# Completion tracking for the two last-group weight loads of each feed-forward, and scratch space for the memory row squares

A Trainium2 kernel in raw Bass, reviewed for correctness before it was run.

## The reference

~~~python
import jax, jax.numpy as jnp
from jax import lax
import numpy as np
D_MODEL = 1024
BATCH = 1
SEQ = 256
DEPTH = 2
HEAD_DIM = 64
MOBA_HEADS = 8
MOBA_BLOCK = 256
MOBA_TOPK = 3
MOBA_Q_CHUNK = 32
FOX_HEADS = 8
FOX_Q_BLOCK = 128
POOL_WINDOWS = (2, 4, 8, 16)
POOL_GROUP = 128
POOL_WIDTH = POOL_GROUP * len(POOL_WINDOWS)
MEM_HEADS = 4
MEM_HEAD_DIM = 128
MEM_LEN = 256
ROPE_THETA = 500000.0
ROT_DIM = HEAD_DIM // 4
N_BRANCH = 4
BRANCH_WIDTH = 512
D_FF = 2816
RMS_EPS = 1e-6
NEG_INF = -1e30
MOBA_WIDTH = MOBA_HEADS * HEAD_DIM
FOX_WIDTH = FOX_HEADS * HEAD_DIM
MEM_WIDTH = MEM_HEADS * MEM_HEAD_DIM
IN_SIZES = (3 * MOBA_WIDTH, 3 * FOX_WIDTH, FOX_HEADS, POOL_WIDTH, MEM_WIDTH, N_BRANCH * D_MODEL)
IN_SPLITS = tuple(sum(IN_SIZES[:i + 1]) for i in range(len(IN_SIZES) - 1))
D_IN = sum(IN_SIZES)
kernel_name = 'hybrid_moba_pool_fox_memory_macaron'
def rms_norm(x, gain):
    x32 = x.astype(jnp.float32)
    y = x32 * lax.rsqrt(jnp.mean(x32 * x32, axis=-1, keepdims=True) + RMS_EPS)
    return (y * gain.astype(jnp.float32)).astype(x.dtype)
def swiglu(h, w_in, w_out):
    g, u = jnp.split(h @ w_in, 2, axis=-1)
    return (jax.nn.silu(g) * u) @ w_out
def to_heads(t, n, d):
    b, s, _ = t.shape
    return t.reshape(b, s, n, d).transpose(0, 2, 1, 3)
def from_heads(t):
    b, n, s, d = t.shape
    return t.transpose(0, 2, 1, 3).reshape(b, s, n * d)
def split_qkv(t, n, d):
    b, s, _ = t.shape
    t = t.reshape(b, s, 3, n, d)
    return (t[:, :, 0].transpose(0, 2, 1, 3), t[:, :, 1].transpose(0, 2, 1, 3),
            t[:, :, 2].transpose(0, 2, 1, 3))
def partial_rotary(x, positions):
    half = ROT_DIM // 2
    inv_freq = jnp.power(ROPE_THETA, -jnp.arange(half, dtype=jnp.float32) * (2.0 / ROT_DIM))
    ang = positions.astype(jnp.float32)[:, None, :, None] * inv_freq
    cos = jnp.cos(ang).astype(x.dtype)
    sin = jnp.sin(ang).astype(x.dtype)
    x1 = x[..., :half]
    x2 = x[..., half:ROT_DIM]
    return jnp.concatenate([x1 * cos - x2 * sin, x2 * cos + x1 * sin, x[..., ROT_DIM:]], axis=-1)
def moba_attention(q, k, v):
    b, h, s, d = q.shape
    n_blk = -(-s // MOBA_BLOCK)
    s_pad = n_blk * MOBA_BLOCK
    pad = ((0, 0), (0, 0), (0, s_pad - s), (0, 0))
    q, k, v = (jnp.pad(t, pad) for t in (q, k, v))
    kb = k.reshape(b, h, n_blk, MOBA_BLOCK, d)
    vb = v.reshape(b, h, n_blk, MOBA_BLOCK, d)
    k_mean = jnp.mean(kb.astype(jnp.float32), axis=3)
    n_sel = min(MOBA_TOPK, n_blk)
    n_chunk = s_pad // MOBA_Q_CHUNK
    qc = q.reshape(b, h, n_chunk, MOBA_Q_CHUNK, d).transpose(2, 0, 1, 3, 4)
    b_idx = jnp.arange(b)[:, None, None, None]
    h_idx = jnp.arange(h)[None, :, None, None]
    scale = d ** -0.5
    def chunk(args):
        q_i, c_i = args
        start = c_i * MOBA_Q_CHUNK
        blk = start // MOBA_BLOCK
        q_pos = start + jnp.arange(MOBA_Q_CHUNK)
        gate = jnp.einsum('bhqd,bhnd->bhqn', q_i.astype(jnp.float32), k_mean)
        gate = jnp.where(jnp.arange(n_blk) < blk, gate, NEG_INF)
        _, sel = lax.top_k(gate, n_sel)
        valid = sel < blk
        k_sel = kb[b_idx, h_idx, sel]
        v_sel = vb[b_idx, h_idx, sel]
        s_sel = jnp.einsum('bhqd,bhqkld->bhqkl', q_i, k_sel).astype(jnp.float32) * scale
        s_sel = jnp.where(valid[..., None], s_sel, NEG_INF)
        s_sel = s_sel.reshape(b, h, MOBA_Q_CHUNK, n_sel * MOBA_BLOCK)
        k_own = lax.dynamic_index_in_dim(kb, blk, axis=2, keepdims=False)
        v_own = lax.dynamic_index_in_dim(vb, blk, axis=2, keepdims=False)
        s_own = jnp.einsum('bhqd,bhld->bhql', q_i, k_own).astype(jnp.float32) * scale
        k_pos = blk * MOBA_BLOCK + jnp.arange(MOBA_BLOCK)
        s_own = jnp.where(k_pos[None, :] <= q_pos[:, None], s_own, NEG_INF)
        p = jax.nn.softmax(jnp.concatenate([s_sel, s_own], axis=-1), axis=-1).astype(v.dtype)
        p_sel = p[..., :n_sel * MOBA_BLOCK].reshape(b, h, MOBA_Q_CHUNK, n_sel, MOBA_BLOCK)
        p_own = p[..., n_sel * MOBA_BLOCK:]
        return (jnp.einsum('bhqkl,bhqkld->bhqd', p_sel, v_sel)
                + jnp.einsum('bhql,bhld->bhqd', p_own, v_own))
    out = lax.map(chunk, (qc, jnp.arange(n_chunk)))
    out = out.transpose(1, 2, 0, 3, 4).reshape(b, h, s_pad, d)
    return out[:, :, :s]
def forgetting_attention(q, k, v, log_f):
    b, h, s, d = q.shape
    c = jnp.cumsum(log_f, axis=-1)
    n_blk = s // FOX_Q_BLOCK
    qb = q.reshape(b, h, n_blk, FOX_Q_BLOCK, d).transpose(2, 0, 1, 3, 4)
    cb = c.reshape(b, h, n_blk, FOX_Q_BLOCK).transpose(2, 0, 1, 3)
    k_pos = jnp.arange(s)
    scale = d ** -0.5
    def block(args):
        q_i, c_i, i = args
        q_pos = i * FOX_Q_BLOCK + jnp.arange(FOX_Q_BLOCK)
        logits = (jnp.einsum('bhqd,bhkd->bhqk', q_i, k).astype(jnp.float32) * scale
                  + (c_i[..., None] - c[:, :, None, :]))
        logits = jnp.where(k_pos[None, :] <= q_pos[:, None], logits, NEG_INF)
        p = jax.nn.softmax(logits, axis=-1).astype(v.dtype)
        return jnp.einsum('bhqk,bhkd->bhqd', p, v)
    out = lax.map(block, (qb, cb, jnp.arange(n_blk)))
    return out.transpose(1, 2, 0, 3, 4).reshape(b, h, s, d)
def multiscale_pool(u, pool_mix, pool_scale):
    b, s, _ = u.shape
    ug = u.reshape(b, s, len(POOL_WINDOWS), POOL_GROUP)
    csum = jnp.cumsum(ug.astype(jnp.float32), axis=1)
    t = jnp.arange(s)
    means = []
    for g, w in enumerate(POOL_WINDOWS):
        cg = csum[:, :, g]
        prev = jnp.pad(cg, ((0, 0), (w, 0), (0, 0)))[:, :s]
        cnt = jnp.minimum(t + 1, w).astype(jnp.float32)[None, :, None]
        means.append((cg - prev) / cnt)
    pooled = (jnp.stack(means, axis=2) - ug.astype(jnp.float32)).astype(u.dtype)
    mixed = jnp.einsum('bsgc,gce->bsge', pooled, pool_mix)
    return mixed.reshape(b, s, POOL_WIDTH) * pool_scale
def memory_cross_attention(q_flat, mem, norm_gain, w_kv, q_gain, k_gain):
    q = rms_norm(to_heads(q_flat, MEM_HEADS, MEM_HEAD_DIM), q_gain)
    k_m, v_m = jnp.split(rms_norm(mem, norm_gain) @ w_kv, 2, axis=-1)
    k_m = rms_norm(to_heads(k_m, MEM_HEADS, MEM_HEAD_DIM), k_gain)
    v_m = to_heads(v_m, MEM_HEADS, MEM_HEAD_DIM)
    logits = jnp.einsum('bhqd,bhmd->bhqm', q, k_m).astype(jnp.float32) * (MEM_HEAD_DIM ** -0.5)
    p = jax.nn.softmax(logits, axis=-1).astype(v_m.dtype)
    return from_heads(jnp.einsum('bhqm,bhmd->bhqd', p, v_m))
def hybrid_mixer(h, mem, positions, w_in, b_forget, moba_q_gain, moba_k_gain,
                 fox_q_gain, fox_k_gain, norm_mem, w_mem_kv, mem_q_gain, mem_k_gain,
                 pool_mix, pool_scale, w_branch, w_out):
    b, s, _ = h.shape
    proj = h @ w_in
    moba_qkv, fox_qkv, fox_f, pool_u, mem_q, gate_logits = jnp.split(proj, IN_SPLITS, axis=-1)
    q_a, k_a, v_a = split_qkv(moba_qkv, MOBA_HEADS, HEAD_DIM)
    q_a = partial_rotary(rms_norm(q_a, moba_q_gain), positions)
    k_a = partial_rotary(rms_norm(k_a, moba_k_gain), positions)
    o_a = from_heads(moba_attention(q_a, k_a, v_a))
    o_b = multiscale_pool(pool_u, pool_mix, pool_scale)
    q_c, k_c, v_c = split_qkv(fox_qkv, FOX_HEADS, HEAD_DIM)
    log_f = jax.nn.log_sigmoid((fox_f + b_forget).astype(jnp.float32)).transpose(0, 2, 1)
    o_c = from_heads(forgetting_attention(rms_norm(q_c, fox_q_gain), rms_norm(k_c, fox_k_gain),
                                          v_c, log_f))
    o_m = memory_cross_attention(mem_q, mem, norm_mem, w_mem_kv, mem_q_gain, mem_k_gain)
    branches = jnp.stack([o_a, o_b, o_c, o_m], axis=2)
    y = jnp.einsum('bsnc,ncd->bsnd', branches, w_branch)
    gates = jax.nn.sigmoid(gate_logits.reshape(b, s, N_BRANCH, D_MODEL))
    return jnp.sum(gates * y, axis=2) @ w_out
def setup_inputs(seed: int = 0) -> dict:
    key = jax.random.key(seed)
    ks = jax.random.split(key, 26)
    f32 = jnp.float32
    def dense(k, shape, fan_in):
        return jax.random.normal(k, shape, f32) * (fan_in ** -0.5)
    def gain(k, shape):
        return 1.0 + 0.05 * jax.random.normal(k, shape, f32)
    x = jax.random.normal(ks[0], (BATCH, SEQ, D_MODEL), f32)
    mem = jax.random.normal(ks[1], (BATCH, MEM_LEN, D_MODEL), f32)
    offsets = jax.random.randint(ks[2], (BATCH, 1), 0, 1024, dtype=jnp.int32)
    positions = offsets + jnp.arange(SEQ, dtype=jnp.int32)[None, :]
    L = DEPTH
    return {
        'x': x,
        'mem': mem,
        'positions': positions,
        'norm_ffn1': gain(ks[3], (L, D_MODEL)),
        'w_ffn1_in': dense(ks[4], (L, D_MODEL, 2 * D_FF), D_MODEL),
        'w_ffn1_out': dense(ks[5], (L, D_FF, D_MODEL), D_FF),
        'norm_mix': gain(ks[6], (L, D_MODEL)),
        'w_in': dense(ks[7], (L, D_MODEL, D_IN), D_MODEL),
        'b_forget': jax.random.uniform(ks[8], (L, FOX_HEADS), f32, 1.0, 5.0),
        'moba_q_gain': gain(ks[9], (L, HEAD_DIM)),
        'moba_k_gain': gain(ks[10], (L, HEAD_DIM)),
        'fox_q_gain': gain(ks[11], (L, HEAD_DIM)),
        'fox_k_gain': gain(ks[12], (L, HEAD_DIM)),
        'norm_mem': gain(ks[13], (L, D_MODEL)),
        'w_mem_kv': dense(ks[14], (L, D_MODEL, 2 * MEM_WIDTH), D_MODEL),
        'mem_q_gain': gain(ks[15], (L, MEM_HEAD_DIM)),
        'mem_k_gain': gain(ks[16], (L, MEM_HEAD_DIM)),
        'pool_mix': dense(ks[17], (L, len(POOL_WINDOWS), POOL_GROUP, POOL_GROUP), POOL_GROUP),
        'pool_scale': gain(ks[18], (L, POOL_WIDTH)),
        'w_branch': dense(ks[19], (L, N_BRANCH, BRANCH_WIDTH, D_MODEL), BRANCH_WIDTH),
        'w_out': dense(ks[20], (L, D_MODEL, D_MODEL), D_MODEL),
        'norm_ffn2': gain(ks[21], (L, D_MODEL)),
        'w_ffn2_in': dense(ks[22], (L, D_MODEL, 2 * D_FF), D_MODEL),
        'w_ffn2_out': dense(ks[23], (L, D_FF, D_MODEL), D_FF),
    }
def reference(x, mem, positions, norm_ffn1, w_ffn1_in, w_ffn1_out, norm_mix, w_in, b_forget,
              moba_q_gain, moba_k_gain, fox_q_gain, fox_k_gain, norm_mem, w_mem_kv,
              mem_q_gain, mem_k_gain, pool_mix, pool_scale, w_branch, w_out,
              norm_ffn2, w_ffn2_in, w_ffn2_out):
    for l in range(DEPTH):
        x = x + 0.5 * swiglu(rms_norm(x, norm_ffn1[l]), w_ffn1_in[l], w_ffn1_out[l])
        x = x + hybrid_mixer(rms_norm(x, norm_mix[l]), mem, positions, w_in[l], b_forget[l],
                             moba_q_gain[l], moba_k_gain[l], fox_q_gain[l], fox_k_gain[l],
                             norm_mem[l], w_mem_kv[l], mem_q_gain[l], mem_k_gain[l],
                             pool_mix[l], pool_scale[l], w_branch[l], w_out[l])
        x = x + 0.5 * swiglu(rms_norm(x, norm_ffn2[l]), w_ffn2_in[l], w_ffn2_out[l])
    return x
_drawn_inputs = setup_inputs
def setup_inputs(seed=0):
    import zlib
    import numpy as np
    out = dict(_drawn_inputs(seed))
    spreads = {}
    factors = {'moba_q_gain': 8.0,
     'moba_k_gain': 8.0,
     'fox_q_gain': 5.616,
     'fox_k_gain': 6.667,
     'norm_mem': 8.0,
     'mem_q_gain': 8.0,
     'mem_k_gain': 8.0}
    for name, (base, spread) in spreads.items():
        noise = np.random.default_rng([zlib.crc32(name.encode()), seed]).standard_normal(out[name].shape)
        drawn = base * np.exp(spread * noise) if base else spread * noise
        out[name] = __import__('jax').numpy.asarray(drawn.astype(out[name].dtype))
    for name, factor in factors.items():
        out[name] = (out[name] * factor).astype(out[name].dtype)
    return out
~~~

## The kernel before

This version failed with a semaphore race:

~~~text
SemaphoreRace: Activation (I-8066) waits for semaphore $148 tail_ready >= 16, which can be met by SP (I-112) (incremented it to 16) and also by SP (I-115) (incremented it to 32): on hardware the wait may pass after either.
~~~

Parts that the change does not touch are left out, as marked.

~~~python
from contextlib import ExitStack
import numpy as np
import concourse.bass as bass
from concourse import mybir
F32 = mybir.dt.float32
F32R = mybir.dt.float32r
I32 = mybir.dt.int32
U16 = mybir.dt.uint16
ACT = mybir.ActivationFunctionType
ALU = mybir.AluOpType
AX = mybir.AxisListType
P = 128
DEPTH, SEQ, DM, DFF = 2, 256, 1024, 2816
NT = SEQ // P
KC = DM // P
FC = DFF // P
HD, NH = 64, 8
MHD, MH = 128, 4
BW, BC = 512, 4
EPS = 1e-6
WINDOWS = (2, 4, 8, 16)
NEG = -1e30
IN_F = 6 * NH * HD
IN_POOL = IN_F + NH
IN_MEMQ = IN_POOL + BW
IN_GATE = IN_MEMQ + BW
RAW, SLOTS = 4, 4
LO_ROW, GATE_ROW = 32, 40
LOADW, UNITW = 2048, 1024
FFN_STEPS = FC + FC // 2
GROUPS, GROUP = 6, 512
FFN1_0 = 0
MIX0 = FFN1_0 + FFN_STEPS
MIX = []
# ... lines 35 to 67 left out
STEPS = FFN2_0 + FFN_STEPS
UNITS = 2 * STEPS
assert STEPS % RAW == 0 and UNITS % SLOTS == 0
BLOCK_KIND, BLOCK_OF = {}, {}
# ... lines 72 to 75 left out
BY_ACT = ("mk", "mv", "va", "vc", "pu", "gate")
# ... lines 77 to 83 left out
START, MIDDLE, EARLY, END = range(4)
TASKS = {}
# ... lines 86 to 97 left out
_plan("qkT", 2, _step_of("vc", None, 1))
TASKS.setdefault(("ACT", _step_of("y", (1, 1)), END), []).append(("forget", None))
TASKS.setdefault(("DVE", _step_of("ka"), MIDDLE), []).append(("forget", None))
for t in range(NT):
    TASKS.setdefault(("DVE", _step_of("vc"), (MIDDLE, EARLY)[t]), []).append(("causal", t))
# ... lines 103 to 117 left out
SPLITS = ["pooled", "mixed", "o0", "o1", "o2", "z0", "z1"]
TURNED = ["z0", "z1"]
NORMED = ["mk", "qm", "qa", "ka", "qc", "kc"]
MEM, MOBA, FOX = range(3)
# ... lines 122 to 126 left out
def build(nc, x_d, mem_d, w1i_d, w1o_d, win_d, wkv_d, pmix_d, wbr_d, wout_d, w2i_d, w2o_d,
          gains_d, pos_d, const_d, freq_d, out_d):
    ctx = ExitStack()
    with ctx:
        def sb(name, shape, dt=F32, scope=ctx):
            return scope.enter_context(nc.sbuf_tensor(name, shape, dt))
# ... lines 133 to 137 left out
        NORM_AT, POOL_AT, HEAD_AT, FORGET_AT, MOBA_AT, N_GAINS = 0, 32, 36, 40, 41, 169
        MEMORY_AT = NORM_AT + 3 * KC
# ... lines 140 to 153 left out
        hss = sb("hss", [P, 16])
        mem_ss = sb("mem_ss", [P, NT])
        mx = sb("mx", [P, 8])
        nmx = sb("nmx", [P, 8])
        den = sb("den", [P, 2, 8])
        rden = sb("rden", [P, 8])
        x = sb("x", [P, NT, DM])
        memN = sb("memN", [P, KC, SEQ])
        hT_both = sb("hT", [P, KC, 2, SEQ], F32R)
        hT = [hT_both[:, :, part, :] for part in range(2)]
        raw = sb("raw", [P, RAW, LOADW])
        ring = [sb("ring_hi", [P, SLOTS, UNITW], F32R), sb("ring_lo", [P, SLOTS, UNITW], F32R)]
        with ExitStack() as ffn:
            act_hi = sb("act_hi", [P, FC, SEQ], F32R, ffn)
            act_lo = sb("act_lo", [P, FC, SEQ], F32R, ffn)
            planes = sb("planes", [P, 2 * NT * GROUP], U16, ffn)
        qk = sb("qk", [P, 2, NT, BW])
        vals = sb("vals", [P, 3, NT, BW])
        qkT_buf = sb("qkT", [P, 2, 2, BC, SEQ])
        probs = sb("probs", [P, 1536])
        pT = sb("pT", [P, 3, 512])
        kmem = sb("kmem", [P, NT, BW])
        gate = sb("gate", [P, 2, NT, BW])
        xn = gate[:, :, :, :].rearrange("p a t c -> p a (t c)")
        silu, prod = gate[:, 0], gate[:, 1]
        prodT = sb("prodT", [P, GROUP // P, SEQ])
        with ExitStack() as ffn:
            planes_T = sb("planes_T", [P, 2 * NT * GROUP], U16, ffn)
        brT = [[sb(f"brT{i}_{part}", [P, BC, SEQ], F32R) for part in ("hi", "lo")] for i in range(2)]
        with ExitStack() as early:
            memhT = [sb("memhT_hi", [P, KC, SEQ], F32R, early), sb("memhT_lo", [P, KC, SEQ], F32R, early)]
        pool_in = sb("pool_in", [P, 4, SEQ])
        flat = [vals[:, FOX], qk[:, 1]]
        mem_planes = gate[:, :, :, :].rearrange("p a t c -> p (a t c)").bitcast(U16).rearrange("p (h t c) -> p h t c", h=2, t=NT)
        sums_of = [a.rearrange("p t c -> p (t c)").rearrange("p (g n) -> p g n", g=4) for a in flat]
        forget = sb("forget", [P, NH, P + SEQ])
        mem_planes_T = forget[:, :, :].rearrange("p h s -> p (h s)")[:, 0:NT * DM].bitcast(U16).rearrange("p (h t k s) -> p h t k s", h=2, t=NT, k=KC)
        mem_scratch = forget[:, :, :].rearrange("p h s -> p (h s)")[:, NT * DM:(NT + 1) * DM]
        z = sb("z", [P, NT, DM])
        mk_squares = z[:, 0, :].rearrange("p (t c) -> p t c", t=NT)
        fz, fmin, fna, fe, fl, csum, negc = (qkT_buf[0:NH, FOX % 2, i // BC, i % BC, :] for i in range(7))
        negc_rows = nc.dram_tensor("negc_rows", [NH, SEQ], F32, kind="Internal").ap()
        rot = qkT_buf[:, MOBA % 2, 0, 0:2, :].rearrange("p c n -> p (c n)").rearrange("p (i t h d) -> p i t h d", i=4, t=NT, h=NH)
        psum = ctx.enter_context(nc.psum_tensor("psum", [P, 8, 512], F32))
        bank = [psum[:, i, :] for i in range(8)]
        def tally(name, per_layer, credit=0):
            return Tally(ctx.enter_context(nc.semaphore(name)), per_layer, credit)
        setup_loads = ctx.enter_context(nc.semaphore("setup_loads"))
        x_loaded = [ctx.enter_context(nc.semaphore(f"x_loaded{half}")) for half in range(2)]
        first_rows = [ctx.enter_context(nc.semaphore(f"first_rows{kc}")) for kc in range(2)]
        second_rows = ctx.enter_context(nc.semaphore("second_rows"))
        first_hi = ctx.enter_context(nc.semaphore("first_hi"))
        columns_turned = ctx.enter_context(nc.semaphore("columns_turned"))
        columns_hi = ctx.enter_context(nc.semaphore("columns_hi"))
        columns_ready = ctx.enter_context(nc.semaphore("columns_ready"))
        first_gains = ctx.enter_context(nc.semaphore("first_gains"))
        blank_ready = ctx.enter_context(nc.semaphore("blank_ready"))
        stored = ctx.enter_context(nc.semaphore("stored"))
        raw_ready = [tally(f"raw_ready{i}", 16 * STEPS // RAW) for i in range(RAW)]
        hi_done = tally("hi_done", UNITS)
        lo_done = tally("lo_done", UNITS, 2 * RAW)
        used = tally("used", UNITS, SLOTS)
        mem_loaded = [ctx.enter_context(nc.semaphore(f"mem_loaded{t}")) for t in range(NT)]
        ident_loaded = ctx.enter_context(nc.semaphore("ident_loaded"))
        gains_loaded = ctx.enter_context(nc.semaphore("gains_loaded"))
        mem_squares = ctx.enter_context(nc.semaphore("mem_squares"))
        mem_rows = ctx.enter_context(nc.semaphore("mem_rows"))
        mem_planes_ready = ctx.enter_context(nc.semaphore("mem_planes_ready"))
        mem_planes_turned = ctx.enter_context(nc.semaphore("mem_planes_turned"))
        memN_ready = ctx.enter_context(nc.semaphore("memN_ready"))
        memh_hi = tally("memh_hi", 4)
        memh_ready = tally("memh_ready", 4)
        ang_ready = ctx.enter_context(nc.semaphore("ang_ready"))
        trig_done = ctx.enter_context(nc.semaphore("trig_done"))
        x_ready = tally("x_ready", 12)
        sumsq = tally("sumsq", 12)
        rs_ready = tally("rs_ready", 2)
        xn_first = tally("xn_first", 2)
        xn_second = tally("xn_second", 2)
        xnT = tally("xnT", 4)
        x_turned = tally("x_turned", 8)
        roots_ready = tally("roots_ready", 2)
        h_hi = tally("h_hi", 12)
        h_ready = tally("h_ready", 12)
        silu_done = tally("silu_done", 2 * GROUPS)
        prod_done = tally("prod_done", 2 * GROUPS)
        prod_planes = tally("prod_planes", 2 * GROUPS)
        prod_turned = tally("prod_turned", 2 * 16 * GROUPS)
        prodT_ready = tally("prodT_ready", 2 * GROUPS)
        tail_ready = tally("tail_ready", 2 * 2 * 16)
        act_hi_done = tally("act_hi_done", 2 * GROUPS)
        act_ready = tally("act_ready", 2 * GROUPS)
        rows0_ready = tally("rows0_ready", 1)
        cells_ready = tally("cells_ready", 6)
        taken_act = tally("taken_act", sum(k in BY_ACT for k in BLOCK_KIND.values()))
        taken_dve = tally("taken_dve", sum(k not in BY_ACT for k in BLOCK_KIND.values()))
        norm_mk = tally("norm_mk", 1)
        rotated = tally("rotated", 2)
        squares = tally("squares", 2 * len(NORMED))
        qkT_ps = tally("qkT_ps", 3)
        qT_ready = tally("qT_ready", 3)
        kT_ready = tally("kT_ready", 3)
        scores_ready = tally("scores_ready", 6)
        max_ready = tally("max_ready", 6)
        probs_ready = tally("probs_ready", 6)
        pT_ps = tally("pT_ps", 6)
        pT_act = tally("pT_act", 6)
        pT_dve = tally("pT_dve", 6)
        pv_ready = tally("pv_ready", 6)
        exp_done = tally("exp_done", 6)
        fna_ready = tally("fna_ready", 1)
        fe_done = tally("fe_done", 1)
        fl_done = tally("fl_done", 1)
        negc_ready = tally("negc_ready", 1)
        negc_stored = tally("negc_stored", 16)
        forget_loaded = tally("forget_loaded", 32)
        forget_ready = tally("forget_ready", NT)
        growth_ready = ctx.enter_context(nc.semaphore("growth_ready"))
        pooled_ready = tally("pooled_ready", 2)
# ... lines 273 to 275 left out
        vlink = ctx.enter_context(nc.semaphore("vlink"))
# ... lines 277 to 322 left out
        N_SETUP = 3
        block = ctx.enter_context(nc.Block())
        @block.sync
        def _(sp):
            def load_x(half):
                at = slice(512 * half, 512 * half + 512)
                for t in range(NT):
                    sp.dma_start(x[:, t, at], x_d[0, t * P:(t + 1) * P, at]).then_inc(x_loaded[half], 16)
            def load(L, m, dst, src):
                sp.wait_ge(lo_done.sem, lo_done.at(L, 2 * (m - RAW) + 2))
                sp.dma_start(dst, src).then_inc(raw_ready[m % RAW].sem, 16)
            def turn_group(L, which, i):
                n = 2 * NT * group_width(i)
                sp.wait_ge(prod_planes.sem, prod_planes.at(L, GROUPS * which + i + 1))
                sp.dma_start_transpose(planes_T[:, 0:n].rearrange("p (b s) -> p b s", s=P), planes[:, 0:n]).then_inc(prod_turned.sem, 16)
            def first_loads(w_in):
                def rows(kc, n):
                    return w_in[0:1, kc * P:(kc + n) * P, 0:GROUP].rearrange("a (k p) c -> p (a k) c", p=P)
                def raw_unit(step, k):
                    return unit_words(step, k)[1].rearrange("p (k c) -> p k c", k=2)
                load_x(0)
                for kc in range(2):
                    sp.dma_start(raw_unit(0, 0)[:, kc:kc + 1, :], rows(kc, 1)).then_inc(first_rows[kc], 16)
                sp.dma_start(raw_unit(0, 1), rows(2, 2)).then_inc(raw_ready[0].sem, 16)
                load_x(1)
                sp.dma_start(raw_unit(1, 0), rows(4, 2)).then_inc(second_rows, 16)
                sp.dma_start(raw_unit(1, 1), rows(6, 2)).then_inc(raw_ready[1].sem, 16)
            def ffn_loads(L, which, base, w_in, w_out):
                opening = (L, which) == (0, 0)
                if opening:
                    first_loads(w_in)
                for c in range(2 if opening else 0, FC):
                    i, part, half = c // 4, c // 2 % 2, c % 2
                    rows = slice(half * BW, (half + 1) * BW)
                    dst = raw[:, (base + c) % RAW, :]
                    if i < GROUPS - 1:
                        at = part * DFF + GROUP * i
                        src = w_in[L:L + 1, rows, at:at + GROUP].rearrange("a (k p) c -> p (a k) c", p=P)
                        load(L, base + c, dst.rearrange("p (k c) -> p k c", k=4), src)
                    else:
                        both = dst.rearrange("p (k j c) -> p k j c", k=4, j=2)
                        srcs = [w_in[L:L + 1, rows, at:at + group_width(i)].rearrange("a (k p) c -> p (a k) c", p=P)
                                for at in (GROUP * i, DFF + GROUP * i)]
                        load(L, base + c, both[:, :, 0, :], srcs[0])
                        sp.dma_start(both[:, :, 1, :], srcs[1]).then_inc(tail_ready.sem, 16)
                    if c >= 9 and c % 4 == 1:
                        turn_group(L, which, c // 4 - 2)
                    if opening and c == 12:
                        for t in range(NT):
                            sp.dma_start(z[:, t, :], mem_d[0, t * P:(t + 1) * P, :]).then_inc(mem_loaded[t], 16)
                        sp.dma_start(gains[:, 0, KC:], gains_d[:, 0, KC:]).then_inc(gains_loaded, 16)
                        sp.dma_start(gains[:, 1:, :], gains_d[:, 1:, :]).then_inc(gains_loaded, 16)
                        sp.dma_start(const[:, P:], const_d[:, P:P + SEQ]).then_inc(setup_loads, 16)
                        sp.dma_start(freq[:, :], freq_d).then_inc(setup_loads, 16)
                        sp.dma_start(pos_i[:, :], pos_d).then_inc(setup_loads, 16)
                for r in range(FC // 2):
                    m = base + FC + r
                    src = w_out[L:L + 1, 2 * P * r:2 * P * (r + 1), :].rearrange("a (h p) c -> p (a h) c", p=P)
                    load(L, m, raw[:, m % RAW, :].rearrange("p (h c) -> p h c", h=2), src)
                    if r in (3, 5):
                        turn_group(L, which, 4 if r == 3 else 5)
                    if (L, which, r) == (0, 0, 7):
                        sp.wait_ge(mem_planes_ready, 2)
                        sp.dma_start_transpose(mem_planes_T.rearrange("p h t k s -> p (h t k) s"),
                                               mem_planes.rearrange("p h t c -> p (h t c)")).then_inc(mem_planes_turned, 16)
            for L in range(DEPTH):
                ffn_loads(L, 0, FFN1_0, w1i_d, w1o_d)
                for i, (kind, arg, b, half) in enumerate(MIX):
                    m = MIX0 + i
                    dst = raw[:, m % RAW, :]
                    rows = slice(half * BW, (half + 1) * BW)
                    if kind in ("mk", "mv"):
                        at = {"mk": 0, "mv": BW}[kind]
                        src = wkv_d[bass.ds(L, 1), rows, at:at + BW].rearrange("a (k p) c -> p (a k) c", p=P)
# ... lines 397 to 410 left out
                    else:
                        at = {"qa": 0, "ka": BW, "va": 2 * BW, "qc": 3 * BW, "kc": 4 * BW, "vc": 5 * BW,
                              "pu": IN_POOL, "qm": IN_MEMQ}.get(kind)
                        if kind == "gate":
                            at = IN_GATE + arg[0] * DM + arg[1] * BW
                        src = win_d[bass.ds(L, 1), rows, at:at + BW].rearrange("a (k p) c -> p (a k) c", p=P)
                        dst = dst.rearrange("p (k c) -> p k c", k=4)
                    load(L, m, dst, src)
                ffn_loads(L, 1, FFN2_0, w2i_d, w2o_d)
            for t in range(NT):
                for half in range(2):
                    at = slice(512 * half, 512 * half + 512)
                    sp.wait_ge(x_ready.sem, x_ready.at(DEPTH - 1, 8 + 2 * t + half + 1))
                    sp.dma_start(out_d[0, t * P:(t + 1) * P, at], x[:, t, at]).then_inc(stored, 16)
            sp.wait_ge(stored, 32 * NT)
        @block.tensor
        def _(pe):
# ... lines 428 to 457 left out
            def turn_first(half):
                for t in range(NT):
                    x_there(pe, 0, 0, t, half)
                for kc in range(4 * half, 4 * half + 4):
                    for t in range(NT):
                        mm = pe.transpose(first_bank(kc)[:, t * P:(t + 1) * P], x[:, t, kc * P:(kc + 1) * P], ident)
                    mm.then_inc(columns_turned, 1)
            def hidden(L, which, base):
                opening = (L, which) == (0, 0)
                def columns_there(kc):
# ... lines 468 to 471 left out
                for q in range(2 * GROUPS - 1):
# ... lines 473 to 476 left out
                    for half in range(2):
                        for k in range(2):
                            step, first = base + 2 * q + half, 4 * half + 2 * k
                            w = [unit_slot(part, step, k).rearrange("p (k c) -> p k c", k=2) for part in range(2)]
                            first_unit = opening and (q, half, k) == (0, 0, 0)
# ... lines 482 to 506 left out
            def rows(L, steps, acts, first, last, turning=None, final_cells=False):
# ... lines 508 to 544 left out
                if last:
# ... lines 546 to 552 left out
                    for u in range(len(units)):
                        product(1, u).then_inc(used.sem, 1)
            def feed_forward(L, which, base):
                hidden(L, which, base)
                for r in range(FC // 2 - 1):
                    last = r == FC // 2 - 2
                    n = 4 if last else 2
                    pe.wait_ge(act_ready.sem, act_ready.at(L, GROUPS * which + (2 * r + n - 1) // 4 + 1))
                    rows(L, [base + FC + r + i for i in range(n // 2)], [[a[:, 2 * r + k, :] for k in range(n)] for a in (act_hi, act_lo)],
                         r == 0, last, (lambda: turn(L + 1, 0, 0)) if last and which and L + 1 < DEPTH else None,
                         (L, which) == (DEPTH - 1, 1))
# ... lines 564 to 751 left out
            for L in range(DEPTH):
                feed_forward(L, 0, FFN1_0)
                if L == 0:
                    pe.wait_ge(setup_loads, 16 * N_SETUP)
                mixer(L)
                feed_forward(L, 1, FFN2_0)
        def split_target(name):
            return {"z0": (brT[0], 4, 0.5), "z1": (brT[1], 0, 0.5)}[name]
        def attended_parts(g):
            return [part[:, 2 * (g % 2):2 * (g % 2) + 2, :] for part in brT[{MEM: 1, MOBA: 0, FOX: 1}[g // 2]]]
        HEAD_DST = {"qa": (qk[:, 0], NH), "ka": (qk[:, 1], NH), "qc": (qk[:, 0], NH),
                    "kc": (qk[:, 1], NH), "qm": (qk[:, 0], MH)}
        GATES = [arg for kind, arg, _, _ in MIX if kind == "y"]
        def banks_of(s):
            b = MIX[s - MIX0][2]
            return [bank[2 * (b % 2) + t] for t in range(NT)]
        def gain(L, at):
            return gains[:, L, at:at + 1]
        @block.scalar
        def _(act):
            def hi(L, step, k):
                n = 2 * step + k
                m, view, _ = unit_words(step, k)
                if (L, n) == (0, 2):
                    act.wait_ge(second_rows, 16)
                else:
                    act.wait_ge(raw_ready[m % RAW].sem, raw_ready[m % RAW].at(L, 16 * (m // RAW + 1)))
                for which, base in enumerate((FFN1_0, FFN2_0)):
                    if step - base in (FC - 2, FC - 1):
                        act.wait_ge(tail_ready.sem, tail_ready.at(L, 16 * (2 * which + step - base - (FC - 2) + 1)))
                act.wait_ge(used.sem, used.at(L, n + 1 - SLOTS))
                act.activation(unit_out(0, step, k), view, ACT.Copy).then_inc(hi_done.sem, 1)
            def square(t, half):
                at = slice(half * 512, (half + 1) * 512)
                act.activation(xn[:, t, at], x[:, t, at], ACT.Square, accum_out=ss[:, t, half:half + 1]).then_inc(sumsq.sem, 1)
            def norm(L, t):
                for half in range(2):
                    act.wait_ge(x_ready.sem, x_ready.at(L, 2 * t + half + 1))
                    at = slice(half * 512, (half + 1) * 512)
                    act.activation(xn[:, t, at], x[:, t, at], ACT.Square, accum_out=ss[:, t, half:half + 1]).then_inc(sumsq.sem, 1)
            def norm_second(L, t):
                act.wait_ge(rs_ready.sem, rs_ready.at(L, t + 1))
                act.activation(xn[:, t, 512:], x[:, t, 512:], ACT.Copy, scale=row_rs[:, t:t + 1]).then_inc(xn_second.sem, 1)
            def norm_hi(L, banks):
                for b in range(4):
                    act.wait_ge(xnT.sem, xnT.at(L, b + 1))
                    for kc in (2 * b, 2 * b + 1):
                        last = act.activation(hT[0][:, kc, :], bank[banks + b][:, (kc % 2) * SEQ:(kc % 2 + 1) * SEQ], ACT.Copy,
                                              scale=gain(L, NORM_AT + KC + kc))
                    last.then_inc(h_hi.sem, 1)
            def turned_hi(L, which, b):
                act.wait_ge(x_turned.sem, x_turned.at(L, 4 * which + b + 1))
                for kc in (2 * b, 2 * b + 1):
                    last = act.activation(hT[0][:, kc, :], bank[b][:, (kc % 2) * SEQ:(kc % 2 + 1) * SEQ], ACT.Copy,
                                          scale=gain(L, NORM_AT + 2 * which * KC + kc))
                last.then_inc(h_hi.sem, 1)
            def memory_hi(L):
                for kc in range(KC):
                    last = act.activation(memhT[0][:, kc, :], memN[:, kc, :], ACT.Copy, scale=gain(L, MEMORY_AT + kc))
# ... lines 811 to 820 left out
            def rounded(L, which, i):
                n = group_width(i) // P
                act.wait_ge(prodT_ready.sem, prodT_ready.at(L, GROUPS * which + i + 1))
                act.activation(act_hi[:, 4 * i:4 * i + n, :], prodT[:, 0:n, :], ACT.Copy).then_inc(act_hi_done.sem, 1)
            def hidden(L, which, base):
                for c in range(FC):
                    hi(L, base + c + 2, 0)
                    hi(L, base + c + 2, 1)
                    if c % 4 == 1:
                        gated(L, which, c // 4)
# ... lines 831 to 843 left out
                norm(L, 1)
                norm_second(L, 1)
                hi(L, s + 3, 1)
            def into_ffn(L, s):
                layer, step = later(L, s + 2)
                which = 1 if step else 0
                for t in range(NT):
                    x_there(act, layer, which, t, 0)
                    square(t, 0)
                turned_hi(layer, which, 0)
                turned_hi(layer, which, 1)
                ahead(L, s)
                ahead(L, s + 1, 0)
                x_there(act, layer, which, 0, 1)
                square(0, 1)
                turned_hi(layer, which, 2)
                turned_hi(layer, which, 3)
                x_there(act, layer, which, 1, 1)
                square(1, 1)
                ahead(L, s + 1, 1)
            def feed_forward(L, which, base):
                hidden(L, which, base)
                for r in range(FC // 2 - 2):
                    ahead(L, base + FC + r)
                    if r in (0, 2):
                        rounded(L, which, 4 if r == 0 else 5)
                    if (L, which, r) == (0, 0, 0):
                        for t in range(NT):
                            act.wait_ge(mem_loaded[t], 16)
                            act.activation(mem_scratch, z[:, t, :], ACT.Square, accum_out=mem_ss[:, t:t + 1]).then_inc(mem_squares, 1)
                    if (L, which, r) == (0, 0, 3):
                        act.wait_ge(ang_ready, 1)
                        act.activation(sinv[:, :, :], ang[:, :, :], ACT.Sin)
                        act.activation(absang[:, :, :], ang[:, :, :], ACT.Abs).then_inc(trig_done, 1)
                        act.wait_ge(ang_ready, 2)
                        act.activation(cosv[:, :, :], turns[:, :, :], ACT.Sin).then_inc(trig_done, 1)
                    if (which, r) == (0, 6):
                        if L == 0:
                            act.wait_ge(gains_loaded, 32)
                            act.wait_ge(memN_ready, 2)
                        memory_hi(L)
                s = base + FFN_STEPS - 2
                if which == 0:
                    into_mixer(L, s)
                elif L + 1 < DEPTH:
                    into_ffn(L, s)
            def split(L, name):
                dst, first, factor = split_target(name)
                at = 2 * TURNED.index(name)
                for b in range(2):
                    act.wait_ge(split_ps.sem, split_ps.at(L, at + b + 1))
                    act.activation(dst[0][:, 2 * b:2 * b + 2, :], bank[first + b][:, :].rearrange("p (c t) -> p c t", c=2), ACT.Copy,
                                   scale=factor).then_inc(split_hi.sem, 1)
            def task(L, stage, arg):
                if stage == "norm":
                    norm_hi(L, 4)
                elif stage == "mk":
                    act.wait_ge(taken_act.sem, taken_act.at(L, release("mk")))
                    for t in range(NT):
                        act.activation(mk_squares[:, t, :], kmem[:, t, :], ACT.Square).then_inc(squares.sem, 1)
                elif stage == "qkT":
                    act.wait_ge(qkT_ps.sem, qkT_ps.at(L, arg + 1))
# ... lines 906 to 912 left out
                elif stage == "exps":
                    act.wait_ge(max_ready.sem, max_ready.at(L, arg + 1))
                    if arg // 2 != MEM:
                        for i in range(4):
                            for t in range(NT):
                                at = 768 * (i // 2) + (i % 2) * P if t == 0 else 768 * (i // 2) + SEQ + (i % 2) * SEQ
                                p = probs[:, at:at + (t + 1) * P]
                                last = act.activation(p, p, ACT.Exp, bias=nmx[:, 4 * t + i:4 * t + i + 1], scale=HD ** -0.5,
                                                      accum_out=den[:, arg % 2, 4 * t + i:4 * t + i + 1])
                    else:
                        if arg:
                            act.wait_ge(pT_ps.sem, pT_ps.at(L, arg))
                        for i in range(2):
                            for t in range(NT):
                                last = act.activation(probs[:, t * 512 + i * SEQ:t * 512 + (i + 1) * SEQ],
                                                      bank[4 + t][:, i * SEQ:(i + 1) * SEQ], ACT.Exp,
                                                      bias=nmx[:, 2 * t + i:2 * t + i + 1], scale=MHD ** -0.5,
                                                      accum_out=den[:, arg % 2, 2 * t + i:2 * t + i + 1])
                    last.then_inc(exp_done.sem, 1)
                elif stage == "probsT":
# ... lines 933 to 938 left out
                elif stage == "values":
                    act.wait_ge(pv_ready.sem, pv_ready.at(L, arg + 1))
                    act.activation(attended_parts(arg)[0], bank[7][:, :].rearrange("p (c t) -> p c t", c=2), ACT.Copy)\
                        .then_inc(split_hi.sem, 1)
                elif stage == "forget":
                    act.wait_ge(fna_ready.sem, fna_ready.at(L, 1))
                    act.activation(fe, fna, ACT.Exp).then_inc(fe_done.sem, 1)
# ... lines 946 to 949 left out
            def serve(L, s, kind, arg, half):
# ... lines 951 to 957 left out
                elif half == 1 and kind != "out":
# ... lines 959 to 967 left out
                    elif kind == "pu":
                        act.activation(pool_in[:, :, :], psum[:, 4:8, SEQ:2 * SEQ], ACT.Copy).then_inc(taken_act.sem, 1)
                    elif kind in BY_ACT:
                        dst = kmem if kind == "mk" else vals[:, {"mv": MEM, "va": MOBA, "vc": FOX}[kind]]
# ... lines 972 to 974 left out
                    else:
# ... lines 976 to 978 left out
                        for t in range(NT):
                            act.activation(dst[:, t, :], banks[t][:, :], ACT.Square).then_inc(squares.sem, 1)
            def tasks(L, i, slot):
                for stage, targ in TASKS.get(("ACT", MIX0 + i, slot), ()):
# ... lines 983 to 1022 left out
        def _(pool):
# ... lines 1024 to 1045 left out
            turn_groups(0, 0)
            pool.wait_ge(mem_squares, NT)
            for t in range(NT):
                pool.wait_ge(mem_rows, t + 1)
# ... lines 1050 to 1059 left out
            for L in range(DEPTH):
# ... lines 1061 to 1064 left out
                pool.wait_ge(negc_stored.sem, negc_stored.at(L, 16))
                pool.dma_start(forget[:, :, 0:P], negc_rows[None, :, 0:P].to_broadcast([P, NH, P])).then_inc(forget_loaded.sem, 16)
                pool.dma_start(forget[:, :, P:], negc_rows[None, :, :].to_broadcast([P, NH, SEQ])).then_inc(forget_loaded.sem, 16)
                turn_groups(L, 1)
        @block.vector
        def _(dve):
# ... lines 1071 to 1095 left out
            def norm(L, t):
                dve.wait_ge(sumsq.sem, sumsq.at(L, 4 + 2 * t + 1))
                link(dve.tensor_scalar(ms[:, 0:1], ss[:, t, 0:1], -0.5 / DM, -0.5 * EPS, ALU.mult, ALU.add))
                dve.wait_ge(sumsq.sem, sumsq.at(L, 4 + 2 * t + 2))
                link(dve.scalar_tensor_tensor(ms[:, 0:1], ss[:, t, 1:2], -0.5 / DM, ms[:, 0:1], ALU.mult, ALU.add))
                newton_row(row_rs[:, t:t + 1], rs_ready)
                dve.wait_ge(rs_ready.sem, rs_ready.at(L, t + 1))
# ... lines 1103 to 1115 left out
            def roots(L, which):
                dve.wait_ge(sumsq.sem, sumsq.at(L, 8 * which + 4))
                link(dve.tensor_tensor(hss[:, 0:NT], ss[:, :, 0], ss[:, :, 1], ALU.add))
                link(dve.tensor_scalar(ms[:, 0:NT], hss[:, 0:NT], 1.0 / DM, EPS, ALU.mult, ALU.add))
                newton(rs[:, 0:NT], ms[:, 0:NT], NT)
                dve.sem_inc(roots_ready.sem, 1)
# ... lines 1122 to 1129 left out
            def product(L, which, i):
                step = (FFN2_0 if which else FFN1_0) + min(4 * i + 3, FC - 1)
                dve.wait_ge(used.sem, used.at(L, 2 * step + 2))
                dve.wait_ge(silu_done.sem, silu_done.at(L, GROUPS * which + i + 1))
# ... lines 1134 to 1139 left out
            def remainder(L, which, i):
                at = slice(4 * i, 4 * i + group_width(i) // P)
                dve.wait_ge(act_hi_done.sem, act_hi_done.at(L, GROUPS * which + i + 1))
                dve.tensor_tensor(act_lo[:, at, :], prodT[:, 0:group_width(i) // P, :], act_hi[:, at, :].bitcast(F32), ALU.subtract)\
                    .then_inc(act_ready.sem, 1)
            def hidden(L, which, base):
                for c in range(FC):
                    lo(L, base + c + 2, 0)
                    lo(L, base + c + 2, 1)
                    if c % 4 == 3 or c == FC - 1:
                        product(L, which, c // 4)
                    if c % 4 == 2 and c >= 6:
# ... lines 1152 to 1196 left out
            def angles():
# ... lines 1198 to 1207 left out
                dve.tensor_scalar(turns[:, :, :], absang[:, :, :], -1.0, float(np.pi / 2), ALU.mult, ALU.add).then_inc(ang_ready, 1)
            def feed_forward(L, which, base):
                hidden(L, which, base)
                for r in range(FC // 2 - 2):
                    ahead(L, base + FC + r)
                    if r in (0, 2):
                        remainder(L, which, 4 if r == 0 else 5)
                    if (L, which, r) == (0, 0, 1):
                        dve.wait_ge(mem_squares, NT)
                        link(dve.tensor_scalar(ms[:, 0:NT], mem_ss[:, :], 1.0 / DM, EPS, ALU.mult, ALU.add))
                        newton(rs[:, 0:NT], ms[:, 0:NT], NT)
                    if (L, which, r) == (0, 0, 2):
# ... lines 1220 to 1225 left out
                    if which == 0 and r in (7, 8):
                        memory_lo(L, range(4 * (r - 7), 4 * (r - 7) + 4))
                s = base + FFN_STEPS - 2
                if which == 0:
                    into_mixer(L, s)
# ... lines 1231 to 1248 left out
            def task(L, stage, arg):
# ... lines 1250 to 1267 left out
                elif stage == "scores":
                    dve.wait_ge(scores_ready.sem, scores_ready.at(L, arg + 1))
                    if arg // 2 != MEM:
                        if arg // 2 == MOBA:
                            adds = [mask[:, None, None, P:SEQ].to_broadcast([P, 2, 2, P]), mask[:, None, None, :].to_broadcast([P, 2, 2, SEQ])]
                        else:
                            if arg == 2 * FOX:
                                dve.wait_ge(forget_ready.sem, forget_ready.at(L, NT))
                            h = 4 * (arg - 2 * FOX)
                            adds = [forget[:, h:h + 4, keys].rearrange("p (j odd) k -> p odd j k", odd=2) for keys in (slice(0, P), slice(P, P + SEQ))]
                        for t, add in enumerate(adds):
                            last = dve.tensor_tensor(scored(t), psum[:, 5 - t:8 - t:2, 0:SEQ * (t + 1)].rearrange("p odd (j k) -> p odd j k", j=2),
# ... lines 1280 to 1290 left out
                elif stage == "causal":
                    if arg == 0:
                        dve.wait_ge(forget_loaded.sem, forget_loaded.at(L, 32))
                    own_keys = forget[:, :, 2 * P * arg:2 * P * arg + P]
                    dve.tensor_tensor(own_keys, own_keys, mask[:, None, P:SEQ].to_broadcast([P, NH, P]), ALU.add)\
                        .then_inc(forget_ready.sem, 1)
                elif stage == "forget":
                    dve.wait_ge(fl_done.sem, fl_done.at(L, 1))
                    link(dve.tensor_tensor_scan(csum, fmin, fl, 0.0, ALU.add, ALU.subtract))
# ... lines 1300 to 1326 left out
                elif stage == "pooled":
# ... lines 1328 to 1333 left out
                    for i in range(2):
                        for g in (i, i + 2):
                            own = sums_of[i][:, g, :]
                            last = dve.scalar_tensor_tensor(own, own, 1.0 / WINDOWS[g], pool_in[:, g, :], ALU.mult, ALU.subtract)
                        last.then_inc(pooled_ready.sem, 1)
                elif stage == "pooled_lo":
# ... lines 1340 to 1347 left out
            def doubled(level):
                shift = 1 << level
                src = sums_of[(level - 1) % 2] if level else pool_in
                dst = sums_of[level % 2]
                dve.tensor_copy(dst[:, level:, 0:shift], src[:, level:, 0:shift])
# ... lines 1353 to 1359 left out
            def serve(L, s, kind, arg, half, before_rotary=None):
# ... lines 1361 to 1369 left out
                elif kind == "pu" and half == 1:
                    dve.wait_ge(taken_act.sem, taken_act.at(L, release("pu")))
                    dve.wait_ge(used.sem, used.at(L, 2 * s + 2))
                    link(dve.tensor_tensor(pool_in[:, :, :], psum[:, 4:8, 0:SEQ], pool_in[:, :, :], ALU.add))
                    doubled(0)
                elif kind == "mixing":
# ... lines 1376 to 1468 left out
TWO_PI_PARTS = []
# ... lines 1470 to 1475 left out
_INS = ["x", "mem", "w_ffn1_in", "w_ffn1_out", "w_in", "w_mem_kv", "pool_mix", "w_branch", "w_out",
# ... lines 1477 to 1502 left out
def kernel(**inputs):
# ... lines 1504 to 1507 left out
    def take(name, a):
        arrays[name] = np.ascontiguousarray(a)
        args.append(nc.dram_tensor(name, a.shape, mybir.dt.from_np(a.dtype), kind="ExternalInput").ap())
# ... lines 1511 to 1517 left out
    args.append(nc.dram_tensor("out_dram", (1, SEQ, DM), F32, kind="ExternalOutput").ap())
# ... lines 1519 to 1522 left out
~~~

## The change

The last hidden group of each feed-forward is 256 columns wide, so each of its two raw slots is filled by two DMAs, and the second DMA has its own completion semaphore. The change gives each row half its own semaphore, `tail_ready[0]` and `tail_ready[1]`, so that a wait for one half can be met only by that half's load. It also gives the two `Square` activations over the memory rows separate throw-away outputs. One lies in `pool_in` and the other in the tail of `forget`, both idle at that point.

~~~diff
--- before.py
+++ after.py
@@ -187,9 +187,9 @@
         mem_planes = gate[:, :, :, :].rearrange("p a t c -> p (a t c)").bitcast(U16).rearrange("p (h t c) -> p h t c", h=2, t=NT)
         sums_of = [a.rearrange("p t c -> p (t c)").rearrange("p (g n) -> p g n", g=4) for a in flat]
         forget = sb("forget", [P, NH, P + SEQ])
         mem_planes_T = forget[:, :, :].rearrange("p h s -> p (h s)")[:, 0:NT * DM].bitcast(U16).rearrange("p (h t k s) -> p h t k s", h=2, t=NT, k=KC)
-        mem_scratch = forget[:, :, :].rearrange("p h s -> p (h s)")[:, NT * DM:(NT + 1) * DM]
+        mem_scratch = [pool_in[:, :, :].rearrange("p g n -> p (g n)"), forget[:, :, :].rearrange("p h s -> p (h s)")[:, NT * DM:]]
         z = sb("z", [P, NT, DM])
         mk_squares = z[:, 0, :].rearrange("p (t c) -> p t c", t=NT)
         fz, fmin, fna, fe, fl, csum, negc = (qkT_buf[0:NH, FOX % 2, i // BC, i % BC, :] for i in range(7))
         negc_rows = nc.dram_tensor("negc_rows", [NH, SEQ], F32, kind="Internal").ap()
@@ -239,9 +239,9 @@
         prod_done = tally("prod_done", 2 * GROUPS)
         prod_planes = tally("prod_planes", 2 * GROUPS)
         prod_turned = tally("prod_turned", 2 * 16 * GROUPS)
         prodT_ready = tally("prodT_ready", 2 * GROUPS)
-        tail_ready = tally("tail_ready", 2 * 2 * 16)
+        tail_ready = [tally(f"tail_ready{half}", 2 * 16) for half in range(2)]
         act_hi_done = tally("act_hi_done", 2 * GROUPS)
         act_ready = tally("act_ready", 2 * GROUPS)
         rows0_ready = tally("rows0_ready", 1)
         cells_ready = tally("cells_ready", 6)
@@ -363,9 +363,9 @@
                         both = dst.rearrange("p (k j c) -> p k j c", k=4, j=2)
                         srcs = [w_in[L:L + 1, rows, at:at + group_width(i)].rearrange("a (k p) c -> p (a k) c", p=P)
                                 for at in (GROUP * i, DFF + GROUP * i)]
                         load(L, base + c, both[:, :, 0, :], srcs[0])
-                        sp.dma_start(both[:, :, 1, :], srcs[1]).then_inc(tail_ready.sem, 16)
+                        sp.dma_start(both[:, :, 1, :], srcs[1]).then_inc(tail_ready[half].sem, 16)
                     if c >= 9 and c % 4 == 1:
                         turn_group(L, which, c // 4 - 2)
                     if opening and c == 12:
                         for t in range(NT):
@@ -777,9 +777,10 @@
                 else:
                     act.wait_ge(raw_ready[m % RAW].sem, raw_ready[m % RAW].at(L, 16 * (m // RAW + 1)))
                 for which, base in enumerate((FFN1_0, FFN2_0)):
                     if step - base in (FC - 2, FC - 1):
-                        act.wait_ge(tail_ready.sem, tail_ready.at(L, 16 * (2 * which + step - base - (FC - 2) + 1)))
+                        tail = tail_ready[step - base - (FC - 2)]
+                        act.wait_ge(tail.sem, tail.at(L, 16 * (which + 1)))
                 act.wait_ge(used.sem, used.at(L, n + 1 - SLOTS))
                 act.activation(unit_out(0, step, k), view, ACT.Copy).then_inc(hi_done.sem, 1)
             def square(t, half):
                 at = slice(half * 512, (half + 1) * 512)
@@ -869,9 +870,9 @@
                         rounded(L, which, 4 if r == 0 else 5)
                     if (L, which, r) == (0, 0, 0):
                         for t in range(NT):
                             act.wait_ge(mem_loaded[t], 16)
-                            act.activation(mem_scratch, z[:, t, :], ACT.Square, accum_out=mem_ss[:, t:t + 1]).then_inc(mem_squares, 1)
+                            act.activation(mem_scratch[t], z[:, t, :], ACT.Square, accum_out=mem_ss[:, t:t + 1]).then_inc(mem_squares, 1)
                     if (L, which, r) == (0, 0, 3):
                         act.wait_ge(ang_ready, 1)
                         act.activation(sinv[:, :, :], ang[:, :, :], ACT.Sin)
                         act.activation(absang[:, :, :], ang[:, :, :], ACT.Abs).then_inc(trig_done, 1)
~~~

## The check

The check is the build for the chip, then a run in the instruction-level simulator with its race detector on. The run must end, and the outputs must be finite and agree with the reference within bounds. The ways it can end:

A. it passes
B. a data race: two accesses to the same memory (SBUF, PSUM or DRAM) that nothing orders, a PSUM bank conflict among them
C. a semaphore race: a wait that different increments can meet, or an increment or clear that is not ordered with a wait and can change what the wait sees
D. deadlock or hang: instructions wait on each other for ever, whether the build finds the cycle, the simulator stops, or the run times out
E. NaN or inf turns up in an output or on the way
F. wrong values: finite, but they differ from the reference by more than the check allows
G. a read of memory that was never written or still holds another tile's data, or an access out of bounds
H. the build refuses the kernel: no space, an operand or instruction that the hardware rules do not allow, or a check of the builder such as low-precision accumulation
I. the chip stops the program with an error

## The review, before the run

**Tail semaphores, the old fault.** Loads c = 20 and c = 21 were both in flight on one semaphore, and a wait for 16 could be met by either. The Trainium skill's page "DMA: Bandwidth & Descriptors" says completion is not FIFO per issuing engine and asks for one semaphore per in-flight slot.

**Index match.** `i = c // 4 = 5` holds only for c = 20 and 21, where `half = c % 2` is 0 and 1. `hi` picks `tail_ready[step - base - (FC - 2)]`, and FC = 22 gives 0 for step base+20 and 1 for base+21. The indices agree.

**Counts.** Each semaphore gets 16 per feed-forward and 32 per layer, which matches `tally(..., 2 * 16)`. The waits are `at(L, 16)` and `at(L, 32)`. With per-layer offsets this gives 16, 32, 48, 64 over the kernel, against exactly four DMAs.

**Can a later DMA meet an earlier wait?** The next DMA on the same semaphore belongs to the next feed-forward. It follows a `load`, which waits `lo_done.at(L, 2 * (m - RAW) + 2)`. That count lies far beyond the earlier tail steps. `lo_done` for a step should follow `hi_done`, and ACT's `hi_done` follows the tail wait. So one increment per semaphore is outstanding at a time. Both k units repeat the same wait, which is harmless.

**Raw slot reuse.** The second DMA has no wait of its own but follows the guarded `load` in SP order. ACT waits for both `raw_ready` and the tail before reading. This is safe.

**Scratch shapes.** `pool_in` is 4·256 = 1024 columns. `forget` is 8·384 = 3072 columns, and from `NT * DM` = 2048 it leaves 1024. Both match `z[:, t, :]`. `mem_planes_T` uses columns 0 to 2047 of `forget`, which is disjoint.

**Scratch aliasing, the new risk.** `memhT` is allocated in the closed `early` scope, so its 16 KiB lies under `pool_in` (4 KiB) and `forget` (12 KiB).
- Scratch 0 covers the first half of `memhT_hi`, and scratch 1 the second half of `memhT_lo`.
- Both are written at (L, which, r) = (0, 0, 0), before any `memhT` data exists.
- ACT overwrites scratch 0 in `memory_hi` at r = 6, after `act.wait_ge(memN_ready, 2)`. That depends on the memory planes, hence on `mem_rows` and `mem_squares`.
- DVE overwrites scratch 1 in `memory_lo` at r = 7 and 8, after `dve.wait_ge(mem_squares, NT)` at r = 1.
- - Apart from `mem_planes_T` and the overlaid `memhT`, real data reaches `pool_in` and `forget` only in the mixer.

Nothing reads the scratch, and `mem_ss` gets one column per t. Two back-to-back ACT writes no longer share bytes.

**Other shared DMA semaphores.** `gains_loaded` is waited at 32 for two DMAs, `forget_loaded` at 32 for two, and `stored` at 64 for four. PE waits `setup_loads` at 48 for three. These are full counts. `mem_loaded[t]` is one semaphore per DMA. `raw_ready` carries one load at a time per slot. `prod_turned` needs the planes to be rewritten only after the transpose, in code not shown, but earlier groups use the same path.

**Resources.** One semaphore is added. The old `tail_ready` was $148, and roughly 35 follow it, so the numbering stays below 256. SBUF use is unchanged.

**Deadlock.** No wait depends on a new producer, and the SP order is the same. SP's memory transpose after load r = 7 needs only `lo_done` up to step base+FC+3, which does not require ACT to pass r = 6.

**Numerics.** No output value changes.

**Least trust.** The mixer and everything else after the first tail load may never have run under the race detector, since the earlier run stopped there. Its PSUM sharing and overlaid buffers are mostly not visible. The second doubt is an unseen use of `mem_scratch` as a single view.

Chances: A 0.64, B 0.13, C 0.08, D 0.03, E 0.01, F 0.05, G 0.02, H 0.03, I 0.01.

Forecast: A.

## The result

The version passed the check. It also gave the right result on a Trainium2 chip.

## Why

**The fault that was there.** In the failing run an ACT wait for `tail_ready >= 16` could be met by SP (I-112) or by SP (I-115).

These are the second DMAs of c = 20 and c = 21. SP issues the one for c = 21 after a `load` that waits `lo_done.at(L, 2 * (m - RAW) + 2)`. With m = base + 21 and RAW = 4, that asks for both units of step base + 17. It says nothing about step base + 20, so both tail DMAs could be in flight on one semaphore.

**What orders them now.** The DMA increments `tail_ready[half]`, and ACT takes `tail_ready[step - base - (FC - 2)]`. FC is 22, so steps base + 20 and base + 21 map to 0 and 1, the same values as `c % 2`.

The next increment of either semaphore comes one feed-forward later. For half 0 of the second feed-forward, SP first waits for both lo units of step FFN2_0 + 16. If `lo` follows `hi_done`, as its use implies, ACT has by then long passed the tail wait of FFN1. The body of `lo` is left out, but the race detector's clean run agrees.

**The counts.** Each semaphore gets 16 per feed-forward, so it reaches 16, 32, 48 and 64 over two layers. The waits are `at(L, 16 * (which + 1))` with 32 per layer. Had the old `2 * 2 * 16` stayed as the per-layer figure, and if `at` adds L times it, layer 1 would wait for 80 and 96 against a final 64 and would hang (not run). A swapped index would make ACT wait for the other half's tail load (not run).

**The raw slot.** The tail DMA has no wait of its own. It follows the guarded `load` of the same slot in SP's order, and it writes `both[:, :, 1, :]`, the columns the first DMA does not touch. ACT waits for `raw_ready` and for the tail before it reads.

**The scratch.** Before, both `Square` activations wrote one buffer. The wait on `mem_loaded[t]` between them says nothing about whether the first had finished. Now they write disjoint bytes: `pool_in` (1024 columns) and columns 2048 to 3071 of `forget`. `mem_planes_T` holds columns 0 to 2047.

`memhT`, from the closed `early` scope, is 16 KiB per partition, exactly `pool_in` plus `forget`. Its writers come later.
- ACT runs `memory_hi` at r = 6 behind `act.wait_ge(memN_ready, 2)`.
- DVE has waited `mem_squares` for NT at r = 1, before `memory_lo` at r = 7 and 8.

A scratch starting below column 2048 would overlap `mem_planes_T` (not run).

**No new cycle.** In SP's order, the wait for `mem_planes_ready` comes after the load of r = 7 and before that of r = 8. Its shown inputs on Pool are `turn_groups(0, 0)`, `mem_squares` and `mem_rows`. ACT raises `mem_squares` at r = 0, well before its own wait for `memN_ready` at r = 6. The change moves none of these.

**What stays open.** No run has only one of the two edits. ACT meets the tail wait inside `hidden`, before the memory squares, and the failing run's report names only that wait. Whether the shared scratch would have been reported is not run.

## On a chip

One simulator run shows one order of DMA completion. On the chip up to 16 engines finish a DMA independently and a later DMA may complete first; the Trainium skill's page "DMA: Bandwidth & Descriptors" says this of the chip. The chip gave the right result here, which covers the orders that occurred there. For the tail loads, other orders rest on the full-count wait on a semaphore with one DMA outstanding, as read from the code.

## The review in hindsight

The forecast was right. The deciding step was to follow the next increment of the same semaphore: "So one increment per semaphore is outstanding at a time", together with the count of 16, 32, 48, 64 against four DMAs. The scratch was then closed by byte ranges and by the waits ahead of `memory_hi` and `memory_lo`.

Two small flaws did not alter the outcome. The deadlock paragraph says the memory transpose "needs only `lo_done` up to step base+FC+3", but the code also has `sp.wait_ge(mem_planes_ready, 2)` just before it. That wait had to be traced to Pool and to ACT's squares at r = 0 before a cycle could be ruled out.

The review also says DVE overwrites scratch 1 at r = 7 and 8. By the ranges passed to `memory_lo`, the second half of `memhT_lo` is reached only at r = 8.

## What to carry to other kernels

When two DMAs can be in flight on one semaphore, a wait for the first count can be met by the second, even if one engine issues both in order; the race detector reported it in the failing run, and the Trainium skill's page "DMA: Bandwidth & Descriptors" asks for one semaphore per in-flight slot. After splitting a semaphore, redo three things: the index on both sides, the per-period total, and the wait that holds back the next increment until the earlier wait has passed. When scratch moves into borrowed memory, list every overlaid tensor by byte range and find what orders its last use before the scratch write and its first write after it.
